# A change to a kernel

A Trainium2 kernel in Tile. Each change is traced through the code before it is run; then its result is given, and at the end why.

## The inputs

From the reference program:

~~~python
D_MODEL = 1024
BATCH = 1
SEQ = 2048
DEPTH = 1
CTX_LEN = 256
GRID_W = 64
EPS = 1e-6
MIX_WIDTH = D_MODEL
GLA_WIDTH = MIX_WIDTH // 2
DIFF_WIDTH = MIX_WIDTH - GLA_WIDTH
GLA_HEADS = 4
GLA_DV = GLA_WIDTH // GLA_HEADS
GLA_DK = GLA_DV // 2
GLA_QK = GLA_HEADS * GLA_DK
GLA_GATE_RANK = 16
GLA_GATE_NORM = 16.0
GLA_CHUNK = 64
DIFF_HEADS = 4
DIFF_DV = DIFF_WIDTH // DIFF_HEADS
DIFF_DH = DIFF_DV // 2
ROPE_BASE = 10000.0
ROPE_AXIS_DIM = DIFF_DH // 2
Q_BLOCK = 128
FFN_HIDDEN = ((8 * D_MODEL // 3 + 255) // 256) * 256
IN_SIZES = (GLA_QK, GLA_QK, GLA_WIDTH, GLA_WIDTH, 2 * GLA_GATE_RANK, DIFF_WIDTH, DIFF_WIDTH, DIFF_WIDTH)
W_IN_COLS = sum(IN_SIZES)
kernel_name = "hymba_gla_diffattn_dit_block"
_drawn_inputs = setup_inputs
def setup_inputs(seed: int = 0) -> dict:
    key = jax.random.key(seed)
    ks = jax.random.split(key, 20)
    f32 = jnp.float32
    nrm = lambda k, shape, s: jax.random.normal(k, shape, f32) * s
    return {
        "x": nrm(ks[0], (BATCH, SEQ, D_MODEL), 1.0),
        "c": nrm(ks[1], (BATCH, D_MODEL), 1.0),
        "ctx": nrm(ks[2], (BATCH, CTX_LEN, D_MODEL), 1.0),
        "c_ctx": nrm(ks[3], (D_MODEL,), 1.0),
        "w_mod": nrm(ks[4], (DEPTH, D_MODEL, 6 * D_MODEL), 0.5 * D_MODEL ** -0.5),
        "b_mod": nrm(ks[5], (DEPTH, 6 * D_MODEL), 0.01),
        "norm1_g": 1.0 + nrm(ks[6], (DEPTH, D_MODEL), 0.02),
        "w_in": nrm(ks[7], (DEPTH, D_MODEL, W_IN_COLS), D_MODEL ** -0.5),
        "gla_gate_up": nrm(ks[8], (DEPTH, 2, GLA_GATE_RANK, GLA_QK), GLA_GATE_RANK ** -0.5),
        "gla_gate_bias": nrm(ks[9], (DEPTH, 2, GLA_QK), 0.1),
        "gla_norm_g": 1.0 + nrm(ks[10], (DEPTH, GLA_DV), 0.02),
        "diff_q_norm_g": 1.0 + nrm(ks[11], (DEPTH, DIFF_DH), 0.02),
        "diff_k_norm_g": 1.0 + nrm(ks[12], (DEPTH, DIFF_DH), 0.02),
        "diff_lambda_q": nrm(ks[13], (DEPTH, 2, DIFF_DH), 0.1),
        "diff_lambda_k": nrm(ks[14], (DEPTH, 2, DIFF_DH), 0.1),
        "diff_norm_g": 1.0 + nrm(ks[15], (DEPTH, DIFF_DV), 0.02),
        "w_out": nrm(ks[16], (DEPTH, MIX_WIDTH, D_MODEL), MIX_WIDTH ** -0.5),
        "norm2_g": 1.0 + nrm(ks[17], (DEPTH, D_MODEL), 0.02),
        "w_ffn_in": nrm(ks[18], (DEPTH, D_MODEL, 2 * FFN_HIDDEN), D_MODEL ** -0.5),
        "w_ffn_out": nrm(ks[19], (DEPTH, FFN_HIDDEN, D_MODEL), FFN_HIDDEN ** -0.5),
    }
def setup_inputs(seed=0):
    import zlib
    import numpy as np
    out = dict(_drawn_inputs(seed))
    spreads = {}
    factors = {'ctx': 4.672,
     'b_mod': 4.206,
     'norm1_g': 8.0,
     'gla_gate_bias': 8.0,
     'gla_norm_g': 8.0,
     'diff_q_norm_g': 8.0,
     'diff_k_norm_g': 8.0,
     'diff_lambda_q': 8.0,
     'diff_lambda_k': 8.0,
     'diff_norm_g': 8.0,
     'norm2_g': 8.0}
    for name, (base, spread) in spreads.items():
        noise = np.random.default_rng([zlib.crc32(name.encode()), seed]).standard_normal(out[name].shape)
        drawn = base * np.exp(spread * noise) if base else spread * noise
        out[name] = __import__('jax').numpy.asarray(drawn.astype(out[name].dtype))
    for name, factor in factors.items():
        out[name] = (out[name] * factor).astype(out[name].dtype)
    return out
~~~

## The kernel

This version passes the check below. Parts that the changes do not touch are left out, as marked.

~~~python
import math
from contextlib import ExitStack
import numpy as np
import concourse.bass as bass
import concourse.tile as tile
from concourse import mybir
from concourse.masks import make_identity
from concourse._compat import with_exitstack
F32 = mybir.dt.float32
F32R = mybir.dt.float32r
AF = mybir.ActivationFunctionType
ALU = mybir.AluOpType
AX = mybir.AxisListType
PSUM = bass.MemoryType.PSUM
DRAM = bass.MemoryType.DRAM
P = 128
D = 1024
KT = 8
SEQ = 2048
CTX = 256
NK = SEQ + CTX
NG = NK // 256
NT = SEQ // P
HID = 2816
NH = HID // P
EPS = 1e-6
LAM_INIT = 0.8 - 0.6 * math.exp(-0.3 * 0)
GCOLS = 1568
# ... lines 29 to 41 stand in the diff
WPOOL = (0,)
VF = tuple(t for t in range(NK // P) if t % 6 in VFP)
VH = tuple(t for t in range(NK // P) if t not in VF)
LEVELS = (1, 2, 4, 8, 16, 32, 64)
@with_exitstack
def dit_block(ctx: ExitStack, tc: tile.TileContext, x, c, cx, c_ctx, w_mod, b_mod, norm1_g, w_in, gate_up,
              gate_bias, gla_g, qn_g, kn_g, lam_q, lam_k, diff_g, w_out, norm2_g, w_fi, w_fo,
              cosf, sinf, lmask, out, dbg=None):
    nc = tc.nc
    V, S, T, G = nc.vector, nc.scalar, nc.tensor, nc.gpsimd
    ST, LR, SR = nc.sync, nc.sync, nc.sync
    load = nc.sync.dma_start
# ... lines 54 to 59 left out
    dram = ctx.enter_context(tc.tile_pool(name="dram", bufs=1, space=DRAM))
# ... lines 61 to 66 left out
    def mul(o, a, b, eng=None):
        (eng or V).tensor_tensor(out=o, in0=a, in1=b, op=ALU.mult)
    def add(o, a, b, eng=None):
        (eng or V).tensor_tensor(out=o, in0=a, in1=b, op=ALU.add)
    def sub(o, a, b, eng=None):
        (eng or V).tensor_tensor(out=o, in0=a, in1=b, op=ALU.subtract)
    def split(hi, lo, src):
        S.activation(hi, src, AF.Copy)
        sub(lo, src, f(hi))
    def mm3(ps, a, b, start, stop, **how):
        T.matmul(ps, a[0], b[0], start=start, stop=False, **how)
        T.matmul(ps, a[0], b[1], start=False, stop=False, **how)
        T.matmul(ps, a[1], b[0], start=False, stop=stop, **how)
# ... lines 80 to 89 left out
    cc = cols[:, 0:16].rearrange("p (s k) -> p k s", k=KT)
    n1g, n2g = cols[:, 16:24], cols[:, 24:32]
    b2col = cols[:, 32:48]
    Tall = ctile("Tall", [P, NT + 2, 4])
# ... lines 94 to 96 left out
    A1 = ctile("A1", [P, 2, KT])
    B1 = ctile("B1", [P, 2, KT])
    A2 = ctile("A2", [P, KT])
    B2 = ctile("B2", [P, KT])
    gw = ctile("gw", [32, 4, 2, 64])
    l0all = ctile("l0all", [P, NT, 4])
    neglam = ctile("neglam", [P, 1])
    glagain = ctile("glagain", [P, P])
    gt_d = [dtile("gt1", [P, D]), dtile("gt2", [P, D])]
    hd = [(dtile(f"hdh{g}", [P, KT, 256], F32R), dtile(f"hdl{g}", [P, KT, 256], F32R)) for g in range(NG)]
    rs_d = [dtile(f"rs{t}", [P, 512]) for t in range(NT)]
    qi_d = [dtile(f"qi{t}", [P, 512]) for t in range(NT)]
    oi_d = [dtile(f"oi{t}", [P, 512]) for t in range(NT)]
    su_d = [(dtile(f"sf{t}", [64, 512]), dtile(f"ub{t}", [64, 512])) for t in range(NT)]
    q_d = [dtile(f"q{u}", [P, 4, SEQ], F32R) for u in "hl"]
    k_d = [dtile(f"k{u}", [P, 4, NK], F32R) for u in "hl"]
    v_d = {"f": dtile("vf", [P, len(VF), 512]), "h": dtile("vh", [P, len(VH), 512], F32R),
           "l": dtile("vl", [P, len(VH), 512], F32R)}
    md_d = [[dtile(f"md{h}_{t}", [P, P]) for t in range(NT)] for h in range(4)]
    x1_d = [dtile(f"x1_{t}", [P, D]) for t in range(NT)]
    h2_d = [[dtile(f"h2_{k}{b}", [P, 4, 512]) for b in range(2)] for k in range(2)]
    act_d = [[dtile(f"act{h}{b}", [P, 4, NH, P]) for b in range(2)] for h in range(2)]
    def rms_rstd(pool, ss, n, width, nm):
        sd = pool.tile([P, width], F32, name=nm + "_sd", tag=nm + "_sd")
        S.activation(sd, ss, AF.Sqrt, bias=eps_t, scale=1.0 / n)
        rs = pool.tile([P, width], F32, name=nm + "_rs", tag=nm + "_rs")
        V.reciprocal(rs, sd)
        return rs
    def modulated(xin, pool, psp, Ac, Bc, dest, done=None, hb=2):
        xn = []
        for t in range(2):
            n_t = pool.tile([P, D], F32, name="xn", tag="xn")
            ss = pool.tile([P, 1], F32, name="ss", tag="ss")
            S.activation(n_t, xin[t], AF.Square, accum_out=ss)
            rs = rms_rstd(pool, ss, D, 1, "n")
            V.tensor_scalar(out=n_t, in0=xin[t], scalar1=rs, scalar2=None, op0=ALU.mult)
            xn.append(n_t)
        yield
        for kp in range(KT // 2):
            ps = psp.tile([P, 2, 256], F32, name="tp", tag="tp")
            ht = pool.tile([P, 2, 256], F32, name="ht", tag="ht", bufs=hb)
            hi, lo = dest(kp)
            for j in range(2):
                k = 2 * kp + j
                for t in range(2):
                    T.transpose(ps[:, j, t * P:(t + 1) * P], xn[t][:, k * P:(k + 1) * P], ident)
            for j in range(2):
                k = 2 * kp + j
                V.tensor_scalar(out=ht[:, j, :], in0=ps[:, j, :], scalar1=Ac[:, k:k + 1], scalar2=Bc[:, k:k + 1],
                                op0=ALU.mult, op1=ALU.add)
            split(hi, lo, ht)
# ... lines 148 to 150 left out
    with ExitStack() as st:
        wsa = st.enter_context(tc.tile_pool(name="s12a", bufs=1, reuse_waits="tile"))
        hsh = st.enter_context(tc.tile_pool(name="s12h", bufs=2, reuse_waits="tile"))
        wsb = st.enter_context(tc.tile_pool(name="s12b", bufs=1, reuse_waits="tile"))
        st1 = st.enter_context(ExitStack())
        wp = st1.enter_context(tc.tile_pool(name="s1w", bufs=1, reuse_waits="tile"))
        wk = st1.enter_context(tc.tile_pool(name="s1k", bufs=2, reuse_waits="tile"))
        raw = st1.enter_context(tc.tile_pool(name="s1r", bufs=2, reuse_waits="tile"))
        ps_mm = st1.enter_context(tc.tile_pool(name="s1mm", bufs=4, space=PSUM, reuse_waits="tile"))
        ps_tp = st1.enter_context(tc.tile_pool(name="s1tp", bufs=2, space=PSUM, reuse_waits="tile"))
        ps_t4 = st1.enter_context(tc.tile_pool(name="s1t4", bufs=2, space=PSUM, reuse_waits="tile"))
# ... lines 162 to 166 left out
        for t in range(2):
            xt = wk.tile([P, D], F32, name="xt", tag="xt")
            S.dma_start(xt, x[0, (NT - 2 + t) * P:(NT - 1 + t) * P, :])
            xin0.append(xt)
# ... lines 171 to 174 left out
        cch = wp.tile([P, KT, 2], F32R, name="cch")
        ccl = wp.tile([P, KT, 2], F32R, name="ccl")
        split(cch, ccl, cc)
        pmod = [ps_mm.tile([P, 512], F32, name="mm", tag="mm") for _ in range(4)]
        for k in range(KT):
# ... lines 180 to 198 left out
            for j in range(4):
                js = slice(j * 512, (j + 1) * 512)
# ... lines 201 to 205 left out
        V.tensor_scalar(out=dgain, in0=cols[:, 48:49], scalar1=1.0 - LAM_INIT, scalar2=None, op0=ALU.mult)
# ... lines 207 to 246 left out
        V.tensor_reduce(out=le, in_=lq.rearrange("p (z d) -> p z d", d=64), axis=AX.X, op=ALU.add)
        S.activation(le, le, AF.Exp)
        V.scalar_tensor_tensor(out=neglam, in0=le[:, 1:2], scalar=-LAM_INIT, in1=le[:, 0:1], op0=ALU.add, op1=ALU.subtract)
# ... lines 250 to 274 left out
                dst = wk.tile([P, D], F32, name="xt", tag="xt")
# ... lines 276 to 290 left out
        tiles = {}
        def build(g):
            s = 1 if g == 0 else 0
            xin = list(xin0) if g == NG - 1 else []
            for t in range(2 - len(xin)):
                xt = wk.tile([P, D], F32, name="xt", tag="xt")
# ... lines 297 to 313 left out
        def proj(g, t, i):
            hh, hl = tiles[g]
# ... lines 316 to 347 left out
            rs = rms_rstd(wk, ss, 64, 8, "qk")
# ... lines 349 to 386 left out
        for _ in build(NG - 1):
# ... lines 388 to 390 left out
        with tc.manual_schedule(engines={mybir.EngineType.PE}):
# ... lines 392 to 418 left out
        wk = st.enter_context(tc.tile_pool(name="s2k", bufs=2, reuse_waits="tile"))
        gl = st.enter_context(tc.tile_pool(name="s2g", bufs=2, reuse_waits="tile"))
        gz = st.enter_context(tc.tile_pool(name="s2z", bufs=1, reuse_waits="tile"))
        ps_mm = st.enter_context(tc.tile_pool(name="s2mm", bufs=3, space=PSUM, reuse_waits="tile"))
        ps_z = st.enter_context(tc.tile_pool(name="s2zz", bufs=1, space=PSUM, reuse_waits="tile"))
        ps_lv = st.enter_context(tc.tile_pool(name="s2lv", bufs=2, space=PSUM, reuse_waits="tile"))
        ps_gm = st.enter_context(tc.tile_pool(name="s2gm", bufs=2, space=PSUM, reuse_waits="tile"))
# ... lines 426 to 439 left out
        def load_h(g):
            if g < 2:
                hts[g] = tiles[g]
            elif g < NG:
                hh = hsh.tile([P, KT, 256], F32R, name="hh", tag="hh")
                hl = hsh.tile([P, KT, 256], F32R, name="hl", tag="hl")
# ... lines 446 to 467 left out
        def gproj(tt, cols_=(3, 0, 1, 2)):
            g, t = divmod(tt, 2)
            lt = tt - 2
            hh, hl = hts[g]
# ... lines 472 to 508 left out
        def gla_chunk(tt):
# ... lines 510 to 512 left out
            if lat:
# ... lines 514 to 522 left out
                at = gl.tile([P, 4, P], F32, name="at", tag="at")
# ... lines 524 to 581 left out
                S0 = gl.tile([P, 4, P], F32, name="S", tag="S")
# ... lines 583 to 585 left out
                S1 = gl.tile([P, 4, P], F32, name="S", tag="S")
# ... lines 587 to 600 left out
                S1 = gl.tile([P, 4, P], F32, name="S", tag="S")
# ... lines 602 to 612 left out
        with tc.manual_schedule(engines={mybir.EngineType.PE}):
            first, second, late = None, None, []
            for slot in range(2 * NG + 2):
# ... lines 616 to 627 left out
                seq = [q_ for q_ in (first, second) * 6 if q_ is not None]
# ... lines 629 to 631 left out
                seq = iter(seq)
                for u in units:
                    acc_ += u
                    while cnt * step + step / 2 < acc_:
                        q_ = next(seq, None)
# ... lines 637 to 646 left out
                first = gla_chunk(slot) if slot < 2 * NG else None
    marks = []
    with ExitStack() as st:
        sm = st.enter_context(tc.tile_pool(name="s3m", bufs=6, reuse_waits="tile"))
        pa = st.enter_context(tc.tile_pool(name="s3pa", bufs=4, reuse_waits="tile"))
        kv = st.enter_context(tc.tile_pool(name="s3kv", bufs=1, reuse_waits="tile"))
        ap = st.enter_context(tc.tile_pool(name="s3a", bufs=3, reuse_waits="tile"))
        sp = st.enter_context(tc.tile_pool(name="s3s", bufs=2, reuse_waits="tile"))
        qp = st.enter_context(tc.tile_pool(name="s3q", bufs=2, reuse_waits="tile"))
        kp_ = st.enter_context(tc.tile_pool(name="s3k", bufs=3, reuse_waits="tile"))
        pb = st.enter_context(tc.tile_pool(name="s3pb", bufs=PB, reuse_waits="tile"))
        ps_s = st.enter_context(tc.tile_pool(name="s3ps", bufs=NS, space=PSUM, reuse_waits="tile"))
        ps_t = st.enter_context(tc.tile_pool(name="s3pt", bufs=NTB, space=PSUM, reuse_waits="tile"))
        ps_o = st.enter_context(tc.tile_pool(name="s3po", bufs=NO, space=PSUM, reuse_waits="tile"))
# ... lines 661 to 676 left out
        def load_v(h, n):
# ... lines 678 to 680 left out
            for u, m, dt, ld in (("f", nf, F32, load), ("h", nh, F32R, loadr), ("l", nh, F32R, loadr)):
                if m:
                    v.append(kv.tile([P, m, P], dt, name=f"v{u}{n}", tag=f"v{u}{n}"))
# ... lines 684 to 692 left out
        def load_q(h, qb, half):
            qd = [[qp.tile([P, 256], F32R, name=f"q{u}{c_}", tag=f"q{u}{c_}") for c_ in range(2)] for u in "hl"]
            o0 = qb * 512 + half * 256
            for u in range(2):
                for c_ in range(2):
                    for r_ in range(2):
                        loadr(qd[u][c_][r_ * 64:(r_ + 1) * 64, :], q_d[u][c_ * 64:(c_ + 1) * 64, h, o0:o0 + 256])
            qs_[h, qb, half] = qd
        def score_stream():
            later, ring = [], iter(range(64))
            for bi, (h, qb, i0, nq) in enumerate(blocks):
                as_[bi] = []
                for i in range(i0, i0 + nq):
                    qd = qs_[h, qb, i // 2]
                    qc = slice(i % 2 * P, (i % 2 + 1) * P)
                    pr = [(pa if next(ring) % (4 + PB) < 4 else pb).tile([P, NK], F32, name="p0", tag="p0"), sp.tile([P, NK], F32, name="p1", tag="p1")]
                    as_[bi].append(pr[0])
                    ls = []
                    for c_ in range(2):
                        mx = sm.tile([P, 5], F32, name="mx", tag="mx")
                        for j, (o0, n) in enumerate(CH):
                            ps = ps_s.tile([P, 512], F32, name="s", tag="s")
                            T.matmul(ps[:, 0:n], qd[0][c_][:, qc], ks_[h, c_][:, o0:o0 + n], start=True, stop=False)
                            T.matmul(ps[:, 0:n], qd[1][c_][:, qc], ks_[h, c_][:, o0:o0 + n], start=False, stop=True)
                            V.tensor_scalar(out=pr[c_][:, o0:o0 + n], in0=ps[:, 0:n], scalar1=1.0, scalar2=-3.0e38,
                                            op0=ALU.mult, op1=ALU.max, accum_out=mx[:, j:j + 1])
                            if j == len(CH) - 1:
                                nm = sm.tile([P, 1], F32, name="nm", tag="nm")
                                V.tensor_reduce(out=nm, in_=mx, axis=AX.X, op=ALU.max, negate=True)
                                l = l0all[:, qb * 4 + i, h:h + 1] if c_ == 0 else sm.tile([P, 1], F32, name="l1", tag="l1")
                                S.activation(pr[c_], pr[c_], AF.Exp, bias=nm, accum_out=l)
                                ls.append(l)
                                if c_ == 1:
                                    later.append([CD, combine(pr, ls, bi == len(blocks) - 1 and i >= i0 + nq - 2)])
# ... lines 727 to 734 left out
        def combine(pr, ls, last):
            def go():
# ... lines 737 to 739 left out
                V.tensor_scalar(out=cf, in0=ls[0], scalar1=r1, scalar2=neglam, op0=ALU.mult, op1=ALU.mult)
                for e, o0, o1 in CSPLIT:
                    p0, p1 = pr[0][:, o0:o1], pr[1][:, o0:o1]
                    if e == 0 or last:
                        V.scalar_tensor_tensor(out=p0, in0=p1, scalar=cf, in1=p0, op0=ALU.mult, op1=ALU.add)
                    else:
                        V.tensor_scalar(out=p1, in0=p1, scalar1=cf, scalar2=None, op0=ALU.mult)
                        add(p0, p1, p0, G)
            return go
        def av_stream():
            ats, po, ending = {}, None, []
            NB = len(blocks) * NKT
            for p in range(NB + LOOK + 4):
                if p < NB:
# ... lines 754 to 758 left out
                    if kt % 6 in VFP:
                        at = ap.tile([P, 4, P], F32, name="at", tag="at", bufs=LOOK + 2)
                        S.activation(at[:, 0:nq, :], pt[:, 0:nq, :], AF.Copy)
                        ats[p] = (at,)
                    else:
                        ah = ap.tile([P, 4, P], F32R, name="ah", tag="at", bufs=LOOK + 2)
                        al = ap.tile([P, 4, P], F32R, name="al", tag="al", bufs=LOOK + 2)
                        split(ah[:, 0:nq, :], al[:, 0:nq, :], pt[:, 0:nq, :])
# ... lines 767 to 773 left out
                if 0 <= a < NB:
# ... lines 775 to 778 left out
                    at, v = [t_[:, 0:nq, :] for t_ in ats.pop(a)], vs_[h, kt]
                    if kt % 6 in VFP:
                        T.matmul(po[:, 0:nq, :], v[0], at[0], start=kt == 0, stop=kt == NKT - 1)
                    else:
                        mm3(po[:, 0:nq, :], v, at, kt == 0, kt == NKT - 1)
                    if kt == NKT - 1:
                        ot = ap.tile([P, 4, P], F32, name="ot", tag="ot", bufs=1)
                        S.activation(ot[:, 0:nq, :], po[:, 0:nq, :], AF.Copy)
                        ending.append([1, av_end(h, qb * 4 + i0, nq, ot)])
                    if qb == 0 and kt % 6 == 5 and h < 3:
                        load_v(h + 1, kt // 6)
                if p >= NB - NKT:
                    marks.append(tc.cur_priority)
                yield
        def av_end(h, t0, nq, ot):
            def go():
                pn = ps_t.tile([P, 4, P], F32, name="t", tag="t")
                for i in range(nq):
                    T.transpose(pn[:, i, :], ot[:, i, :], ident)
                on = ap.tile([P, 4, P], F32, name="on", tag="on", bufs=1)
                S.activation(on[:, 0:nq, :], pn[:, 0:nq, :], AF.Copy)
# ... lines 800 to 812 left out
        with tc.manual_schedule(engines=MS):
            av = av_stream()
            done = 0
            for n, _ in enumerate(score_stream()):
# ... lines 817 to 823 left out
                while due[done] <= n:
                    next(av)
                    done += 1
            for _ in av:
                pass
    with ExitStack() as st:
# ... lines 830 to 863 stand in the diff
                split(*wo[k], w)
        def gla_out(lt, mixt):
            lo, hi = slice(0, 64), slice(64, 128)
            St = gl.tile([P, 4, P], F32, name="S", tag="S")
            load(St[lo].rearrange("p h d -> p (h d)"), su_d[lt][0])
            if lt == NT - 1:
                load(St[hi].rearrange("p h d -> p (h d)"), sb_d)
            else:
                Ub = gl.tile([P, 4, P], F32, name="Ub", tag="Ub")
                load(Ub[hi].rearrange("p h d -> p (h d)"), su_d[lt + 1][1])
                for h in range(4):
                    V.scalar_tensor_tensor(out=St[hi, h, :], in0=state["St"][hi, h, :], scalar=Tall[hi, lt + 3, h:h + 1],
                                           in1=Ub[hi, h, :], op0=ALU.mult, op1=ALU.add)
            state["St"] = St
            qi = gl.tile([P, 4, P], F32, name="qq", tag="qq", bufs=1)
            load(qi.rearrange("p h t -> p (h t)"), qi_d[lt])
            oi = gl.tile([P, 4, P], F32, name="kk", tag="kk", bufs=1)
            load(oi.rearrange("p h d -> p (h d)"), oi_d[lt])
            rt = gl.tile([P, 512], F32, name="vv", tag="vv", bufs=1)
            load(rt, rs_d[lt])
            po = ps_gm.tile([P, 4, P], F32, name="gm", tag="gm")
# ... lines 885 to 891 stand in the diff
            rs = rms_rstd(gl, ss, P, 4, "g")
            mul(rt.rearrange("p (h d) -> p h d", d=P), rt.rearrange("p (h d) -> p h d", d=P),
                glagain[:, None, :].broadcast_to([P, 4, P]), G)
            mul(oi, oi, rs.unsqueeze(2).broadcast_to([P, 4, P]))
            mul(mixt, rt, oi.rearrange("p h d -> p (h d)"))
        ready = {}
        def prep(lt):
# ... lines 899 to 905 stand in the diff
            ml = ph.tile([P, KT, P], F32R, name="ml", tag="ml")
            ss = pp.tile([P, 4], F32, name="ss4", tag="ss4")
            l2 = pp.tile([P, 4], F32, name="l2", tag="l2")
            for h in range(4):
                S.activation(mh[:, h, :], mx[:, 512 + h * P:512 + (h + 1) * P], AF.Square, accum_out=ss[:, h:h + 1])
            V.scalar_tensor_tensor(out=l2, in0=l0all[:, lt, :], scalar=P * EPS, in1=l0all[:, lt, :],
                                   op0=ALU.mult, op1=ALU.mult)
            add(ss, ss, l2)
            sd = pp.tile([P, 4], F32, name="sd4", tag="sd4")
            S.activation(sd, ss, AF.Sqrt, scale=1.0 / P)
            rs = pp.tile([P, 4], F32, name="rs4", tag="rs4")
            V.reciprocal(rs, sd)
            for h in range(4):
                hs = slice(512 + h * P, 512 + (h + 1) * P)
                S.activation(mx[:, hs], mx[:, hs], AF.Copy, scale=rs[:, h:h + 1])
            ready[lt] = (mh, ml, xt)
            for u in (1, 0):
                yield
                pt = ps_tp.tile([P, 4, P], F32, name="tp", tag="tp")
                for j in range(4):
                    k = 4 * u + j
                    T.transpose(pt[:, j, :], mx[:, k * P:(k + 1) * P], ident)
                if u == 0:
                    split(mh[:, 0:4, :], ml[:, 0:4, :], pt)
                else:
                    S.activation(mh[:, 4:8, :], pt, AF.Copy, scale=dgain)
                    V.scalar_tensor_tensor(out=ml[:, 4:8, :], in0=pt, scalar=dgain, in1=f(mh[:, 4:8, :]),
                                           op0=ALU.mult, op1=ALU.subtract)
        def main(lt):
            mh, ml, xt = ready.pop(lt)
            x1 = x1s[lt] = xt
            for j, order in enumerate((ORD0, ORD1)):
                ps = ps_mm.tile([P, 512], F32, name="mm", tag="mm")
                js = slice(j * 512, (j + 1) * 512)
                for k in order:
                    mm3(ps, (mh[:, k, :], ml[:, k, :]), (wo[k][0][:, js], wo[k][1][:, js]), k == order[0], k == order[-1])
                    if k == order[-1]:
                        mul(ps, ps, gt1[:, js])
                        add(x1[:, js], ps, xt[:, js])
                        if j == 1:
                            G.dma_start(x1_d[lt], x1)
                    yield
        def mod2(g):
            b, o0 = (g % 4) // 2, (g % 2) * 256
            xn = []
            for t in range(2):
                n_t = xnp.tile([P, D], F32, name="xn", tag="xn")
# ... lines 953 to 959 stand in the diff
                ps = ps_tp.tile([P, 2, 256], F32, name="tp", tag="tp")
                kk, k0 = kp // 2, 2 * (kp % 2)
                if g >= 4:
                    ht = hb[kk][b][:, k0:k0 + 2, o0:o0 + 256]
                else:
                    ht = htp.tile([P, 2, 256], F32, name="ht", tag="ht")
                for j in range(2):
                    k = 2 * kp + j
                    for t in range(2):
                        T.transpose(ps[:, j, t * P:(t + 1) * P], xn[t][:, k * P:(k + 1) * P], ident)
                for j in range(2):
                    k = 2 * kp + j
                    V.tensor_scalar(out=ht[:, j, :], in0=ps[:, j, :], scalar1=A2[:, k:k + 1], scalar2=B2[:, k:k + 1],
                                    op0=ALU.mult, op1=ALU.add)
                if g < 4:
                    store(h2_d[kk][b][:, k0:k0 + 2, o0:o0 + 256], ht)
                if g == 4 and kp == 3:
                    early_ops()
                yield
        def early_ops():
            (b11, b12), (b21, b22) = hb
            split(*slots[0], b11)
# ... lines 982 to 1013 stand in the diff
                slots[i] = slot(sl0 if i < 2 else sl1, i)
            if i == 1:
                add(b11, b11, b12)
            if i == 4:
                sub(b12, b22, b11)
            if i == 5:
                sub(b21, b21, b11)
            split(*slots[i], (b11, b11, b21, b12, b12, b21, b22)[i])
        def last_group():
            xt = h2p.tile([P, 2, D], F32, name="lx", tag="hb00")
            xn = h2p.tile([P, 2, D], F32, name="lxn", tag="hb01")
            ht = h2p.tile([P, KT, 256], F32, name="lht", tag="hb10")
            ss = tmp.tile([P, 2], F32, name="lss", tag="lss")
            for t in range(2):
                load(xt[:, t, :], x1_d[t])
            for t in range(2):
                S.activation(xn[:, t, :], xt[:, t, :], AF.Square, accum_out=ss[:, t:t + 1])
            rs = rms_rstd(tmp, ss, D, 2, "l")
            for t in range(2):
                V.tensor_scalar(out=xn[:, t, :], in0=xt[:, t, :], scalar1=rs[:, t:t + 1], scalar2=None, op0=ALU.mult)
            yield
            for kp in range(KT // 2):
                ps = ps5.tile([P, 2, 256], F32, name="p1", tag="p1")
                for j in range(2):
                    for t in range(2):
                        k = 2 * kp + j
                        T.transpose(ps[:, j, t * P:(t + 1) * P], xn[:, t, k * P:(k + 1) * P], ident)
                for j in range(2):
                    k = 2 * kp + j
                    V.tensor_scalar(out=ht[:, k, :], in0=ps[:, j, :], scalar1=A2[:, k:k + 1], scalar2=B2[:, k:k + 1],
                                    op0=ALU.mult, op1=ALU.add)
# ... lines 1045 to 1047 left out
        work = [(1, j) for j in range(NH)] + [(0, j) for j in reversed(range(NH))]
        raws, kept, sums = {}, {}, {}
        def fetch(n):
            j = work[n][1]
            w = rwp.tile([P, KT, 2, P], F32, name="wi", tag="wi")
            for u in range(2):
                load(w[:, :, u, :], w_fi[0, :, u * HID + j * P:u * HID + (j + 1) * P].rearrange("(k p) n -> p k n", p=P))
            raws[n] = w
        def weights(n, i):
            if n == NH:
                return
            if i == 0:
                w = raws.pop(n)
                a11, a12, a21, a22 = [w[:, 4 * k:4 * k + 4, u, :] for u in range(2) for k in range(2)]
                sums[n] = a11, None, a12, None, a21, a22, None
            a11, s2, a12, s3, a21, a22, _ = sums[n]
            if i == 1:
                s2 = tmp.tile([P, 4, P], F32, name="s2", tag="s2")
                s3 = tmp.tile([P, 4, P], F32, name="s3", tag="s3")
                sub(s3, a11, a21)
                add(a21, a21, a22)
                sub(s2, a21, a11)
                sums[n] = a11, s2, a12, s3, a21, a22, s2
            if i == 6:
                sub(s2, a12, s2)
            kept[n, i] = [opp.tile([P, 4, P], F32R, name=f"w{u}", tag=f"w{u}") for u in "hl"]
            split(*kept[n, i], sums[n][i])
        banks, e = [None] * 4, {}
        def product(n, i):
            bk, new = SEQ_P[i]
            if new:
                banks[bk] = ps5.tile([P, 512], F32, name=f"p{bk}", tag=f"p{bk}")
            ps = banks[bk]
            wh_, wl_ = kept[n - 1, i] if n == NH else kept[n, i]
            if n == i == 0:
                for u, v in ((wh_, 0), (wh_, 1), (wl_, 0)):
                    for k in range(4):
                        T.matmul(ps, u[:, k, :], slots[0][v][:, k, :], start=u is wh_ and v == k == 0,
                                 stop=u is wl_ and k == 3)
                return ps
            for k in range(4):
                mm3(ps, (wh_[:, k, :], wl_[:, k, :]), (slots[i][0][:, k, :], slots[i][1][:, k, :]),
                    new and k == 0, k == 3, skip_group_check=not new)
            return ps
        def etile(nm, bufs):
            e[nm] = ep.tile([P, 512], F32, name=nm, tag=nm, bufs=bufs)
            return e[nm]
        def finish(n, i, ps):
            half, j = work[n]
            if i == 0:
                S.activation(etile("e1", 2), ps, AF.Copy)
# ... lines 1099 to 1111 left out
                add(e["e1"], ps, e["e1"])
                S.activation(e["e1"], e["e1"], AF.Silu)
                mul(e["e2"], e["e2"], e["e1"])
                store(act_d[half][1][:, :, j, :], e["e2"].rearrange("p (t n) -> p t n", n=P))
        HC = NH // 2
        downs, chunks = {}, {}
        def tokens(lt, c_, ar, pair):
# ... lines 1119 to 1136 stand in the diff
                if n == 3 and i == 0:
                    hb0 = h2_blocks()
                    for k in range(2):
                        for b in range(2):
                            load(hb0[k][b], h2_d[k][b])
                if n == 6 and i == 0:
                    sub(hb0[0][1], hb0[1][1], hb0[0][1])
                ps = product(n, i)
                finish(n, i, ps)
                if n == NH - 1:
# ... lines 1147 to 1209 stand in the diff
_INS = ["x", "c", "ctx", "c_ctx", "w_mod", "b_mod", "norm1_g", "w_in", "gla_gate_up", "gla_gate_bias", "gla_norm_g",
        "diff_q_norm_g", "diff_k_norm_g", "diff_lambda_q", "diff_lambda_k", "diff_norm_g", "w_out", "norm2_g",
        "w_ffn_in", "w_ffn_out"]
def _constants():
    t = np.arange(SEQ)
    row = (t // 64).astype(np.float32)
    col = (t % 64).astype(np.float32)
# ... lines 1217 to 1224 left out
def kernel(**inputs):
# ... lines 1226 to 1229 left out
    for name in _INS:
        a = np.ascontiguousarray(inputs[name])
        arrays[f"in_{name}"] = a
        args.append(nc.dram_tensor(f"in_{name}", a.shape, mybir.dt.from_np(a.dtype), kind="ExternalInput").ap())
    for name, a in _constants().items():
        arrays[f"const_{name}"] = a
        args.append(nc.dram_tensor(f"const_{name}", a.shape, mybir.dt.from_np(a.dtype), kind="ExternalInput").ap())
    res = nc.dram_tensor("res", (1, SEQ, D), F32, kind="ExternalOutput").ap()
# ... lines 1238 to 1241 left out
~~~

## The check

Each version is built for the chip and then run in the instruction-level simulator with its race detector on. The run must end, and the outputs must be finite and agree with the reference within bounds. A version can fail by a data race, a semaphore race, a deadlock, NaN or inf, wrong values, a read of memory that it has not written, or a refusal by the build. The simulator fills memory that was never written with NaN and refuses most reads of bytes that still belong to an earlier tile. Tile gives a tile its slot at its first write; tiles of one tag take their slots in the order in which the code first writes them, while other ready work may be reordered; a deadlock over slots is found when the kernel is built. The race detector takes semaphore waits and drains, with what follows from them, as order. Queue order serves between TensorE's matmuls and transposes, except in the row-tile case below; on another engine it does not order a compute instruction's write after an earlier compute instruction's read, whatever the distance. It also counts as data races, when nothing orders them, two engines on one PSUM bank and 32-partition quadrant, reads included; two matmuls from different row tiles of one tiling mode into one bank and quadrant; and two Pool instructions in which different Q7 cores both read or both write the same 16 partitions, the cores being counted from each operand's start partition. A wait on an engine's compute instruction covers its earlier compute instructions. Most reads of SBUF or PSUM bytes last written under another tensor's name are refused, padding included.

## Change 1, to the kernel above

~~~diff
--- before.py
+++ after.py
@@ -29,13 +29,12 @@
 NS, NTB, NO = 4, 3, 1
 GA, GB, EQB, DEFER = 2, 5, 2, 4
 ORD0, ORD1 = (4, 5, 6, 7, 3, 2, 1, 0), (0, 1, 2, 3, 4, 5, 6, 7)
-AHEAD = 3
+AHEAD, EARLY = 3, 6
 PREP, MOD = (0, 7, 13), (1, 8, 10, 12, 14)
 BKP, BX, TLAG, MT = (7, 15, 23, 31), 42, 18, (2, 10, 18, 24, 44)
 FIRST, LAST = (4,), (4,)
 CD, LAG, LOOK = 4, 12, 2
 MS = {mybir.EngineType.PE}
-MS5 = {mybir.EngineType.PE, mybir.EngineType.DVE, mybir.EngineType.Activation}
 BKL = (3, 6, 9, 12)
 PB, VFP = 6, (0, 3)
 CSPLIT = ((2, 0, 1152), (2, 1152, 2304))
@@ -830,34 +829,36 @@
         h2p = st.enter_context(tc.tile_pool(name="s45h", bufs=1, reuse_waits="tile"))
         pad = st.enter_context(tc.tile_pool(name="s45pad", bufs=1, side="right"))
         G.memset(pad.tile([P, 56], F32, name="pad"), 0.0)
+        sl0 = st.enter_context(tc.tile_pool(name="s45o", bufs=1, reuse_waits="tile"))
         rsk = st.enter_context(ExitStack())
         st6 = st.enter_context(ExitStack())
-        sl0 = st6.enter_context(tc.tile_pool(name="s45o", bufs=1, reuse_waits="tile"))
         def h2_blocks():
             return [[h2p.tile([P, 4, 512], F32, name=f"hb{k}{b}", tag=f"hb{k}{b}") for b in range(2)] for k in range(2)]
         def slot(pool, i):
-            return [pool.tile([P, 4, 512], F32R, name=f"o{i}{u}", tag=f"o{i}{u}") for u in "hl"]
-        hb = h2_blocks()
+            return [first.pop((i, u), None) or pool.tile([P, 4, 512], F32R, name=f"o{i}{u}", tag=f"o{i}{u}") for u in "hl"]
+        hb, first = h2_blocks(), {}
         slots = {i: slot(sl0, i) for i in range(2)}
         st1 = st.enter_context(ExitStack())
-        xp = [st1.enter_context(tc.tile_pool(name=f"s4x{u}", bufs=2, side="right", reuse_waits="tile")) for u in range(2)]
-        xnp = st1.enter_context(tc.tile_pool(name="s4n", bufs=2, side="right", reuse_waits="tile"))
+        xlp = rsk.enter_context(tc.tile_pool(name="s4xl", bufs=1, side="right", reuse_waits="tile"))
         gp = st1.enter_context(tc.tile_pool(name="s4gt", bufs=1, reuse_waits="tile"))
         htp = st1.enter_context(tc.tile_pool(name="s4ht", bufs=2, reuse_waits="tile"))
         wp = st1.enter_context(tc.tile_pool(name="s4w", bufs=1, reuse_waits="tile"))
         ph = st1.enter_context(tc.tile_pool(name="s4h", bufs=2, reuse_waits="tile"))
-        pp = st1.enter_context(tc.tile_pool(name="s4p", bufs=2, reuse_waits="tile"))
-        gl = st1.enter_context(tc.tile_pool(name="s4g", bufs=2, reuse_waits="tile"))
-        wk = st1.enter_context(tc.tile_pool(name="s4k", bufs=2, reuse_waits="tile"))
         ps_gm = st1.enter_context(tc.tile_pool(name="s4gm", bufs=1, space=PSUM, reuse_waits="tile"))
         ps_tp = st1.enter_context(tc.tile_pool(name="s4tp", bufs=3, space=PSUM, reuse_waits="tile"))
         ps_mm = st1.enter_context(tc.tile_pool(name="s4mm", bufs=4, space=PSUM, reuse_waits="tile"))
+        st1e = st1.enter_context(ExitStack())
+        xp = st1e.enter_context(tc.tile_pool(name="s4x", bufs=4, side="right", reuse_waits="tile"))
+        xnp = st1e.enter_context(tc.tile_pool(name="s4n", bufs=2, side="right", reuse_waits="tile"))
+        pp = st1e.enter_context(tc.tile_pool(name="s4p", bufs=2, reuse_waits="tile"))
+        gl = st1e.enter_context(tc.tile_pool(name="s4g", bufs=2, reuse_waits="tile"))
+        wk = st1e.enter_context(tc.tile_pool(name="s4k", bufs=2, reuse_waits="tile"))
         gt1 = gp.tile([P, D], F32, name="gt1")
         load(gt1, gt_d[0])
         state = {}
         wo = {k: tuple(wp.tile([P, D], F32R, name=f"wo{u}_{k}") for u in "hl") for k in ORD1}
         for n, k in enumerate(ORD0):
-            pool, tag = {3: (xnp, "xn"), 2: (xnp, "xn"), 1: (ph, "mh"), 0: (ph, "ml")}.get(k, (xp[k // 2 % 2], "xt"))
+            pool, tag = {3: (xnp, "xn"), 2: (xnp, "xn"), 1: (ph, "mh"), 0: (ph, "ml")}.get(k, (xp, "xt"))
             w = pool.tile([P, D], F32, name="wr", tag=tag)
             load(w, w_out[0, k * P:(k + 1) * P, :])
             with tc.high_priority(offset=tc.cur_priority - marks[3 + 2 * n]):
@@ -885,7 +886,7 @@
             for h in range(4):
                 T.matmul(po[:, h, :], qi[:, h, :], St[:, h, :], start=True, stop=True)
             add(oi, po, oi)
-            sq = gl.tile([P, 4, P], F32, name="at", tag="at", bufs=1)
+            sq = mixt.rearrange("p (h d) -> p h d", d=P)
             S.activation(sq, oi, AF.Square)
             ss = gl.tile([P, 4], F32, name="gss", tag="gss")
             V.tensor_reduce(out=ss, in_=sq, axis=AX.X, op=ALU.add)
@@ -899,7 +900,7 @@
             mx = pp.tile([P, D], F32, name="mx", tag="mx")
             for h in range(4):
                 load(mx[:, 512 + h * P:512 + (h + 1) * P], md_d[h][lt])
-            xt = xp[lt // 2 % 2].tile([P, D], F32, name="xt", tag="xt")
+            xt = (xp if lt else xlp).tile([P, D], F32, name="xt", tag="xt")
             load(xt, x[0, lt * P:(lt + 1) * P, :])
             gla_out(lt, mx[:, 0:512])
             mh = ph.tile([P, KT, P], F32R, name="mh", tag="mh")
@@ -953,7 +954,7 @@
                 ss = wk.tile([P, 1], F32, name="ss", tag="ss")
                 S.activation(n_t, x1s[2 * g + t], AF.Square, accum_out=ss)
                 rs = rms_rstd(wk, ss, D, 1, "n")
-                S.activation(n_t, x1s[2 * g + t], AF.Copy, scale=rs)
+                V.tensor_scalar(out=n_t, in0=x1s[2 * g + t], scalar1=rs, scalar2=None, op0=ALU.mult)
                 xn.append(n_t)
             yield
             for kp in range(KT // 2):
@@ -982,32 +983,7 @@
             sub(b12, b22, b12)
             add(b11, b11, b12)
             split(*slots[1], b11)
-        x1s = {}
-        with tc.manual_schedule(engines=MS):
-            for _ in prep(NT - 1):
-                pass
-            for lt in reversed(range(NT)):
-                seq = {}
-                if lt:
-                    p_ = prep(lt - 1)
-                    for n in PREP:
-                        seq.setdefault(n, []).append(p_)
-                if lt % 2 and lt + 1 < NT:
-                    m_ = mod2((lt + 1) // 2)
-                    for n in MOD:
-                        seq.setdefault(n, []).append(m_)
-                for n, _ in enumerate(main(lt)):
-                    for q_ in seq.get(n, ()):
-                        next(q_, None)
-        st1.close()
         SEQ_P = ((0, True), (1, True), (0, False), (2, True), (3, True), (2, False), (3, False))
-        sl1 = st6.enter_context(tc.tile_pool(name="s5o", bufs=1, reuse_waits="tile"))
-        rwp = rsk.enter_context(tc.tile_pool(name="s5r", bufs=2, side="right", reuse_waits="tile"))
-        opp = st6.enter_context(tc.tile_pool(name="s5w", bufs=7, side="right", reuse_waits="tile"))
-        tmp = st6.enter_context(tc.tile_pool(name="s5t", bufs=1, side="right", reuse_waits="tile"))
-        ep = st6.enter_context(tc.tile_pool(name="s5e", bufs=1, side="right", reuse_waits="tile"))
-        ps5 = st6.enter_context(tc.tile_pool(name="s5ps", bufs=2, space=PSUM, reuse_waits="tile"))
-        slots[6] = slot(sl1, 6)
         def rebuild(blocks, i, fresh):
             (b11, b12), (b21, b22) = blocks
             if fresh:
@@ -1119,18 +1095,65 @@
             load(ar, act_d[lt // 8][lt // 4 % 2][:, lt % 4, c_ * HC:(c_ + 1) * HC])
             split(*pair, ar)
             chunks[lt, c_] = pair
+        def first_pair(t):
+            return [h2p.tile([P, HC, P], F32R, name=f"c{t}{u}", tag=f"hb{t}{u}") for u in range(2)]
+        waiting = []
+        def down_weights(dd, js):
+            b, m = js[0] // len(js) % 2, len(js)
+            w = sl0.tile([P, m, 512], F32, name="wo", tag=f"o{b}h")
+            load(w, w_fo[0, js[0] * P:(js[0] + m) * P, dd * 512:(dd + 1) * 512].rearrange("(j p) n -> p j n", p=P))
+            if dd == 0 and js[0] == 0 or dd == 1 and js[0] in (2, 4):
+                for z in range(0, m, 2):
+                    v = (z if dd == 0 else js[0] - 2) // 2
+                    wt = sl0.tile([P, 2, 2, 512], F32R, name="wot", tag=f"o{v}l")
+                    for q in range(2):
+                        split(wt[:, q, 0], wt[:, q, 1], w[:, z + q])
+                        downs[dd, js[z + q]] = wt[:, q, 0], wt[:, q, 1]
+            else:
+                waiting.extend((dd, j, w[:, z]) for z, j in enumerate(js))
+        def place_weights():
+            for dd, j, w in waiting:
+                wt = wop.tile([P, 2, 512], F32R, name="wot", tag="wot")
+                split(wt[:, 0], wt[:, 1], w)
+                downs[dd, j] = wt[:, 0], wt[:, 1]
+            waiting.clear()
+        x1s = {}
+        with tc.manual_schedule(engines=MS):
+            for _ in prep(NT - 1):
+                pass
+            for lt in reversed(range(1, NT)):
+                seq = {}
+                p_ = prep(lt - 1)
+                for n in PREP:
+                    seq.setdefault(n, []).append(p_)
+                if lt % 2 and lt + 1 < NT:
+                    m_ = mod2((lt + 1) // 2)
+                    for n in MOD:
+                        seq.setdefault(n, []).append(m_)
+                for n, _ in enumerate(main(lt)):
+                    for q_ in seq.get(n, ()):
+                        next(q_, None)
+            st1e.close()
+            rwp = rsk.enter_context(tc.tile_pool(name="s5r", bufs=2, side="right", reuse_waits="tile"))
+            opp = st6.enter_context(tc.tile_pool(name="s5w", bufs=6, side="right", reuse_waits="tile"))
+            tmp = st6.enter_context(tc.tile_pool(name="s5t", bufs=1, side="right", reuse_waits="tile"))
+            fetch(0)
+            for n, _ in enumerate(main(0)):
+                if n % 2 == 0 and n // 2 < EARLY:
+                    weights(0, n // 2)
+        st1.close()
+        sl1 = st6.enter_context(tc.tile_pool(name="s5o", bufs=1, reuse_waits="tile"))
+        ep = st6.enter_context(tc.tile_pool(name="s5e", bufs=1, side="right", reuse_waits="tile"))
+        ps5 = st6.enter_context(tc.tile_pool(name="s5ps", bufs=2, space=PSUM, reuse_waits="tile"))
+        first[6, "h"] = sl1.tile([P, 4, 512], F32R, name="o6h", tag="o6h")
         flat = [(n, i) for n in range(len(work)) for i in range(7)]
-        with tc.manual_schedule(engines=MS5):
-            with tc.high_priority(offset=100):
-                fetch(0)
-                for m in range(AHEAD):
-                    weights(*flat[m])
+        with tc.manual_schedule(engines=MS):
             fetch(1)
             late = last_group()
             for m, (n, i) in enumerate(flat):
                 if n == 0 and i < 5:
-                    rebuild(hb, i + 2, i != 4)
-                if m + AHEAD < len(flat):
+                    rebuild(hb, i + 2, True)
+                if EARLY <= m + AHEAD < len(flat):
                     weights(*flat[m + AHEAD])
                 if n == 1 and i < 6:
                     next(late, None)
@@ -1147,63 +1170,59 @@
                     rebuild(hb0, i, True)
                 if i == 6 and n + 2 < len(work) and n + 2 != NH:
                     fetch(n + 2)
-                if n == len(work) - 1 and i in (0, 4):
-                    t = i // 4
-                    ar = rwp.tile([P, KT * 2 * P], F32, name="ar", tag="wi")
-                    tokens(8 + t, 0, ar[:, 0:HC * P].rearrange("p (j t) -> p j t", t=P),
-                           [h2p.tile([P, 2048], F32R, name=f"c{t}{u}", tag=f"hb{t}{u}")[:, 0:HC * P]
-                            .rearrange("p (j t) -> p j t", t=P) for u in range(2)])
+                if n == len(work) - 3 and i == 0:
+                    tokens(8, 0, h2p.tile([P, HC, P], F32, name="ar", tag="hb10"), first_pair(0))
+                if n == len(work) - 1:
+                    if i in (1, 2):
+                        down_weights(0, range(4 * i - 4, 4 * i))
+                    if i == 4:
+                        ar = rwp.tile([P, KT * 2 * P], F32, name="ar", tag="wi")
+                        tokens(9, 0, ar[:, 0:HC * P].rearrange("p (j t) -> p j t", t=P), first_pair(1))
         st6.close()
         rsk.close()
         gtp = st.enter_context(tc.tile_pool(name="s6g", bufs=1, reuse_waits="tile"))
-        op_ = st.enter_context(tc.tile_pool(name="s6o", bufs=2, reuse_waits="tile"))
-        wrp = st.enter_context(tc.tile_pool(name="s6r", bufs=3, reuse_waits="tile"))
+        acp = st.enter_context(tc.tile_pool(name="s6a", bufs=4, reuse_waits="tile"))
+        wop = st.enter_context(tc.tile_pool(name="s6w", bufs=NH - 2, reuse_waits="tile"))
         arp = st.enter_context(tc.tile_pool(name="s6ar", bufs=2, reuse_waits="tile"))
-        acp = st.enter_context(tc.tile_pool(name="s6a", bufs=4, reuse_waits="tile"))
-        wop = st.enter_context(tc.tile_pool(name="s6w", bufs=NH + 2, reuse_waits="tile"))
         ps6 = st.enter_context(tc.tile_pool(name="s6ps", bufs=4, space=PSUM, reuse_waits="tile"))
-        def down_weights(dd, j):
-            w = wrp.tile([P, 512], F32, name="wo", tag="wo")
-            load(w, w_fo[0, j * P:(j + 1) * P, dd * 512:(dd + 1) * 512])
-            wt = wop.tile([P, 2, 512], F32R, name="wot", tag="wot")
-            split(wt[:, 0], wt[:, 1], w)
-            downs[dd, j] = wt[:, 0], wt[:, 1]
         def next_tokens(lt, c_):
             tokens(lt, c_, arp.tile([P, HC, P], F32, name="ar", tag="ar"),
                    [acp.tile([P, HC, P], F32R, name=f"a{u}", tag=f"a{u}") for u in "hl"])
         pairs = [(dd, lt) for dd in range(2) for lt in (*range(8, 16, 2), *range(0, 8, 2))]
-        with tc.manual_schedule(engines=MS5):
+        with tc.manual_schedule(engines=MS):
             for n, (dd, lt) in enumerate(pairs):
                 js = slice(dd * 512, (dd + 1) * 512)
-                ps, x1t = [], []
+                ps = [ps6.tile([P, 512], F32, name="o", tag="o") for _ in range(2)]
+                x1t = []
                 for c_ in range(2):
                     nx = (n, 1) if c_ == 0 else (n + 1, 0)
                     if n == 0 and c_ == 0:
-                        for j in range(HC):
-                            down_weights(0, j)
+                        place_weights()
                     if nx[0] < len(pairs):
                         for t in range(2):
                             next_tokens(pairs[nx[0]][1] + t, nx[1])
                     if n == 0 and c_ == 0:
-                        for j in range(HC, NH):
-                            down_weights(0, j)
+                        for j in range(8, NH, 4):
+                            down_weights(0, range(j, min(j + 4, NH)))
+                            place_weights()
                         gt2 = gtp.tile([P, D], F32, name="gt2")
                         load(gt2, gt_d[1])
-                    if c_ == 0:
+                    if c_ == 1:
                         for t in range(2):
-                            ps.append(ps6.tile([P, 512], F32, name="o", tag="o"))
-                            x1t.append(op_.tile([P, 512], F32, name="x1t", tag="x1t"))
+                            x1t.append(h2p.tile([P, 512], F32, name="x1t", tag=f"hb{t}0"))
                             load(x1t[t], x1_d[lt + t][:, js])
                     for j in range(c_ * HC, (c_ + 1) * HC):
                         ah, al = zip(*[chunks[lt + t, c_] for t in range(2)])
                         for t in range(2):
                             mm3(ps[t], (ah[t][:, j - c_ * HC, :], al[t][:, j - c_ * HC, :]), downs[dd, j], j == 0, j == NH - 1)
-                        if n == 5 and j < 2:
-                            down_weights(1, j)
-                        if n == 7 and j + 2 < NH:
-                            down_weights(1, j + 2)
+                        if n == 5 and j == 0:
+                            down_weights(1, range(2))
+                            place_weights()
+                        if n == 7 and j % 2 and j + 1 < NH:
+                            down_weights(1, range(j + 1, j + 3))
+                            place_weights()
                 for t in range(2):
-                    o = op_.tile([P, 512], F32, name="ot", tag="ot", bufs=2)
+                    o = h2p.tile([P, 512], F32, name="ot", tag=f"hb{t}1")
                     mul(o, ps[t], gt2[:, js])
                     add(x1t[t], o, x1t[t])
                     store(out[0, (lt + t) * P:(lt + t + 1) * P, js], x1t[t])
~~~

### Trace

1. The hunks, in order.
   - Constants: `EARLY = 6` is added and `MS5` removed.
   - Stage 4 pools: `sl0` moves from `st6` to `st`; `slot` looks first in the dict `first`; `xlp` is added; two `xp` pools become one of 4 buffers; `st1e` holds `xp`, `xnp`, `pp`, `gl`, `wk`.
   - `gla_out`: `sq` becomes a view of `mixt`.
   - `prep`: the tile for `lt == 0` comes from `xlp`.
   - `mod2`: the scaling moves to VectorE.
   - The stage 4 loop moves below the helpers. `main(0)` now runs after `st1e.close()`, interleaved with `fetch(0)` and `weights(0, 0..5)`. `opp` drops from 7 buffers to 6, and only PE is scheduled by hand.
   - `rebuild(hb, i + 2, True)` for every `i`, with `first[6, "h"]` made early.
   - `first_pair` and `down_weights` use tags `hb..`, `o{b}h`, `o{v}l`; `place_weights` takes its tiles from `wop`.
   - Stage 6: `wop` has 20 buffers, and `x1t` and `ot` live in `h2p`.

2. Are `first` and the closures defined in time? `hb, first = h2_blocks(), {}` precedes `slots = {i: slot(sl0, i) ...}`, so `first.pop` finds a dict. At `i == 4` `rebuild` calls `slot(sl1, 6)`, which pops the `o6h` tile and makes `o6l`; both are written by `split` before a product reads them.

3. Is the pool nesting legal? On the right stand `pad`, `xlp`, `xp`, `xnp`; `st1e.close()` takes off the last two, then `rwp`, `opp`, `tmp`, `ep` are added. `st6.close()` takes `ep`, `tmp`, `opp`, and `rsk.close()` takes `rwp`, `xlp`. On the left `pp`, `gl`, `wk` lie above `ph`, and `sl1` is added after `st1.close()`. Both sides unwind last in, first out.

4. Does `main(0)` touch a closed pool? It reads `mh`, `ml` (`ph`), `xt` (`xlp`), `wo` (`wp`), `gt1` (`gp`) and writes `ps_mm`. `prep(0)` finishes inside `main(1)` at n = 13, and `mod2(1)` reads `x1s[2]`, `x1s[3]` there too, its fifth step falling at n = 14. Nothing in `main(0)` uses `st1e`.

5. Do four `xp` slots suffice? The tile of lt = 11 is made by `prep(11)` during `main(12)` and takes the slot of lt = 15 or of lt = 14. Both are last read by the squares and scaling of `mod2(7)` at n = 1 of `main(13)`. Tile 1 takes the slot of tile 5 or of tile 4, both read by `mod2(2)` in `main(3)`, while `prep(1)` runs in `main(2)`. The slots turn over in time.

6. Does `sq` over `mixt` destroy live data? `mixt` is `mx[:, 0:512]`; the loads fill only columns 512 onward. `Square` writes it, the reduction reads it, and the final `mul(mixt, rt, ...)` overwrites it under the same tile. Tile supplies those waits.

7. `mod2` scaling: `tensor_scalar` takes a `[P, 1]` fp32 `rs` and SBUF operands, which the Trainium skill's Vector page allows as a per-partition scalar.

8. Space in the stage 5 phase: `xlp` adds 1024 × 4 = 4096 bytes. `opp` loses one `wh` and one `wl` of 4 × 128 × 4 = 2048 bytes each, also 4096. The net is zero. The total for stages 4 and 6 includes tiles in left-out lines and cannot be formed.

9. Do six `opp` slots carry the weights at the start? Each `kept[n, i]` takes one `wh` and one `wl`. `weights(0, 0..5)` are issued at n = 0, 2, ..., 10 of `main(0)` and fill six slots. `EARLY <= m + AHEAD` first holds at m = 3, giving `weights(0, 6)`. That needs the slot of `kept[0, 0]`, read by `product(0, 0)` at m = 0. It is free by then.

10. A middle trip, n = 10, i = 2: `weights(10, 5)` is written while products (10, 2) onward are pending. That is four live sets, within six.

11. What of the turn between the halves? `weights` has `if n == NH: return`, and `product` has `kept[n - 1, i] if n == NH else kept[n, i]`, with NH = 22. So each of `kept[21, 0..6]` is read twice, at (21, i) and again at (22, i). A tile is released only after all of its accessors.
    - `kept[21, 0]` takes one slot and keeps it until `product(22, 0)`, m = 154.
    - `kept[21, 1]` to `kept[21, 5]` take five more, each kept until (22, 1) to (22, 5). Six slots are then held.
    - `kept[21, 6]` is issued at m + 3 = 153, m = 150, and needs a seventh. The oldest slot is that of `kept[21, 0]`, not free before `product(22, 0)`.

12. Can `product(22, 0)` run ahead? PE is under `manual_schedule`, so its order is the code's: `product(21, 6)` at m = 153, then `product(22, 0)` at m = 154. `product(21, 6)` reads `kept[21, 6]`. The cycle is: write of `kept[21, 6]` waits for release of `kept[21, 0]`; that waits for `product(22, 0)`; that stands behind `product(21, 6)`; that waits for the write of `kept[21, 6]`. Could another slot be free? Both tags have six slots and the count is the same for `wh` and `wl`; no path skips a product for n = 22. With seven buffers, the next tile is `kept[23, 0]`, issued at m = 158, four products after (22, 0), so the old count fitted exactly. With six the cycle stays closed on every run.

13. The remaining places, briefly. `down_weights(0, range(0, 4))` comes after `product(43, 1)`, so `o0h`, `o0l` and `o1l` have had their last reads; `range(4, 8)` at i = 2 takes `o1h`, whose last reader was product (43, 1). In stage 6, `wop` holds j = 4..21 of `dd = 0`, 18 tiles, plus two at n == 5, which is 20. At n == 7, j = 1 refills `o0l` after its tiles 0 and 1 are read, j = 3 refills `o1l`, and j = 5 onward reuses freed `wop` slots. These turn over.

14. Weighing. Stage 4, the slot dict and the stage 6 weights close. The one fault is the count at the turn of the halves: seven operand sets live and six slots. It does not depend on timing, and a cycle over slots is met when the kernel is built, before any value is computed. A refusal for space remains possible only through unseen totals. The forecast is a deadlock over the `wh`/`wl` slots.

Verdict before the run: it deadlocks (chance of passing: 4 in 100).

### Result

The version deadlocked.

~~~text
DeadlockException: Deadlock detected!
Tile o6h_22034 (needed by I-22036, InstActivation from kernel.py::73) is waiting for a slot of tag 'o6h' (without tag= or offset=, a tile's tag is its name) of pool 's5o' (bufs=1); all of that tag's slots are held by o6h_18860.
Tile s2_22117 (needed by I-22121, InstTensorTensor from kernel.py::71) is waiting for a slot of tag 's2' (without tag= or offset=, a tile's tag is its name) of pool 's5t' (bufs=1); all of that tag's slots are held by s2_21841.
Tile wh_21955 (needed by I-21957, InstActivation from kernel.py::73) is waiting for a slot of tag 'wh' (without tag= or offset=, a tile's tag is its name) of pool 's5w' (bufs=6); all of that tag's slots are held by wh_21823, wh_21846, wh_21866, wh_21886, wh_21909, wh_21932.
Tile wi_22303 (needed by I-22304, InstDMACopy from kernel.py::1030) is waiting for a slot of tag 'wi' (without tag= or offset=, a tile's tag is its name) of pool 's5r' (bufs=2); all of that tag's slots are held by wi_22038, wi_22162.
Tile wo_25025 (needed by I-25026, InstDMACopy from kernel.py::1104) is waiting for a slot of tag 'o0h' of pool 's45o' (bufs=1); all of that tag's slots are held by o0h_21905.
Tile s3_22259 (needed by I-22260, InstTensorTensor from kernel.py::71) is waiting for a slot of tag 's3' (without tag= or offset=, a tile's tag is its name) of pool 's5t' (bufs=1); all of that tag's slots are held by s3_22118.
Tile wo_25055 (needed by I-25056, InstDMACopy from kernel.py::1104) is waiting for a slot of tag 'o1h' of pool 's45o' (bufs=1); all of that tag's slots are held by o1h_21927.
Tile x1t_25310 (needed by I-25311, InstDMACopy from kernel.py::1213) is waiting for a slot of tag 'hb00' of pool 's45h' (bufs=1); all of that tag's slots are held by c00_24723.
If the tiles on a line above must be live at the same time, raise bufs= for their tag or give some of them another tag.
  line 1257, in kernel: with tile.TileContext(nc) as tc:
~~~

## Trying a fix

Step 11 found it: `wh_21955` is `kept[21, 6]`, and the six holders `wh_21823` to `wh_21932` are `kept[21, 0]` to `kept[21, 5]`. A seventh set is needed in stage 5 only, in the 4096 bytes that `xlp` gives back if it closes with `st1`.

~~~diff
--- before.py
+++ after.py
@@ -840,5 +840,5 @@
         slots = {i: slot(sl0, i) for i in range(2)}
         st1 = st.enter_context(ExitStack())
-        xlp = rsk.enter_context(tc.tile_pool(name="s4xl", bufs=1, side="right", reuse_waits="tile"))
+        xlp = st1.enter_context(tc.tile_pool(name="s4xl", bufs=1, reuse_waits="tile"))
         gp = st1.enter_context(tc.tile_pool(name="s4gt", bufs=1, reuse_waits="tile"))
         htp = st1.enter_context(tc.tile_pool(name="s4ht", bufs=2, reuse_waits="tile"))
@@ -1047,5 +1047,5 @@
             if i == 6:
                 sub(s2, a12, s2)
-            kept[n, i] = [opp.tile([P, 4, P], F32R, name=f"w{u}", tag=f"w{u}") for u in "hl"]
+            kept[n, i] = [(op6 if i == 6 else opp).tile([P, 4, P], F32R, name=f"w{u}", tag=f"w{u}") for u in "hl"]
             split(*kept[n, i], sums[n][i])
         banks, e = [None] * 4, {}
@@ -1144,4 +1144,5 @@
         st1.close()
         sl1 = st6.enter_context(tc.tile_pool(name="s5o", bufs=1, reuse_waits="tile"))
+        op6 = st6.enter_context(tc.tile_pool(name="s5v", bufs=1, side="right", reuse_waits="tile"))
         ep = st6.enter_context(tc.tile_pool(name="s5e", bufs=1, side="right", reuse_waits="tile"))
         ps5 = st6.enter_context(tc.tile_pool(name="s5ps", bufs=2, space=PSUM, reuse_waits="tile"))
~~~

`kept[n, 6]` gets its own slot, free after `product(n, 6)`, or after `product(22, 6)` at the turn; the six `opp` slots then rotate over i = 0 to 5. `kept[23, 0]` is issued at m = 158, after `product(22, 0)` at 154. Moving `xlp` left keeps the total of stage 4 and of `main(0)`, and pays for `op6` in stage 5. Totals through left-out tiles, or a race that the deadlock hid, remain the risk. Chance of passing: 80 in 100.

The patched version passed the check.

The run confirms that the slot cycle is gone, that the pools fit and that no later fault was hidden; the patched version was not run on a chip. The patch cures the fault. It gives up the saving of one operand set in stage 5 and the place of `xlp` on the right. By the code, the `wi` slot left spare by `n + 2 != NH` could also hold `kept[21, 6]`; no run tested the `xlp` hunk alone.

## Why change 1 failed

The rule is that Tile releases a tile only after all of its accessors, so a tag needs as many slots as it has tiles live at once. The count comes from the turn between the halves, where one set of seven operand pairs serves two passes. Before the change, `bufs=7` fitted exactly. The `o6h`, `s2`, `s3`, `wi`, `wo` and `x1t` lines of the message are likely downstream of this cycle.

On a chip. The build stops while the instructions are being ordered, so no program exists and nothing reaches a chip.

The trace in hindsight. Steps 11 and 12 decided it. Recounting gives 21·7 + 6 = 153 and 22·7 = 154, and `kept[23, 0]` at 161 − 3 = 158, as written. The first result settles the slot count. That build stopped on the cycle, so steps 5, 6 and 13 were not put to a run there; the patched version keeps those lines and passed. Step 8 left the space totals of stages 4 and 6 open for want of left-out lines. The patched version moves `xlp` to the left without changing the stage 4 total and leaves the stage 6 pools alone, so its pass shows that they fit. No second fault showed.

To carry over. When a change lowers `bufs` on a tag or lengthens the life of its tiles, count the tiles live at the loop's exceptional turn, here where one set is kept for two passes, and not only at a middle trip. Then check whether the reader that frees the oldest slot can run without the tile that waits for that slot, given the order in which its engine issues.
